# A change to a kernel

A Trainium2 kernel in raw Bass. Each change is traced through the code before it is run; then its result is given, and at the end why.

## The inputs

From the reference program:

~~~python
D_MODEL = 1024
BATCH = 1
SEQ = 256
DEPTH = 2
N_MIXERS = 3
D_FF = 2816
N_SUB = 3
EPS = 1e-6
A_HEADS = 8
A_DK = D_MODEL // A_HEADS
A_DV = D_MODEL // A_HEADS
A_CHUNK = 64
B_HEADS = 8
B_DH = D_MODEL // (2 * B_HEADS)
B_ROT = B_DH // 4
ROPE_THETA = 500000.0
Q_BLOCK = 128
C_WIDTH = 3
N_A = (DEPTH + 2) // N_MIXERS
N_B = (DEPTH + 1) // N_MIXERS
N_C = DEPTH // N_MIXERS
HEAD_DIM = 64
NSA_HEADS = 8
NSA_KV_GROUPS = 2
NSA_HPG = NSA_HEADS // NSA_KV_GROUPS
NSA_WIDTH = NSA_HEADS * HEAD_DIM
KV_WIDTH = NSA_KV_GROUPS * HEAD_DIM
CMP_BLOCK = 32
CMP_STRIDE = 16
CMP_HIDDEN = 128
SEL_BLOCK = 64
SEL_TOPK = 16
WINDOW = 512
GM_GROUPS = 8
GM_CHUNK = 128
GM_WIDTH = GM_GROUPS * HEAD_DIM
N_BRANCH = 2
ROPE_THETA_2 = 10000.0
NEG = -1e30
FORCE = 1e4
IN_SIZES = [NSA_WIDTH, 6 * KV_WIDTH, 3 * NSA_HEADS, 2 * GM_WIDTH, D_MODEL, D_MODEL]
IN_WIDTH = sum(IN_SIZES)
IN_SPLITS = np.cumsum(IN_SIZES)[:-1].tolist()
_drawn_inputs = setup_inputs
def setup_inputs(seed=0):
    out = dict(first_inputs(seed))
    for name, value in second_inputs(seed + 1).items():
        if name != "x":
            out[name + "_2"] = value
    return out
def setup_inputs(seed=0):
    import zlib
    import numpy as np
    out = dict(_drawn_inputs(seed))
    spreads = {}
    factors = {'a_onorm': 4.339,
     'b_qk_g': 5.111,
     'b_subln': 54.256,
     'cmp_pe_2': 52.242,
     'gm_ln_g_2': 61.268,
     'gm_ln_b_2': 69.567,
     'gm_bs_2': 46.308,
     'cmp_w1_2': 3.975,
     'cmp_w2_2': 3.597,
     'ffn_w_in_2': 3.253,
     'ffn_w_out_2': 3.278}
    for name, (base, spread) in spreads.items():
        noise = np.random.default_rng([zlib.crc32(name.encode()), seed]).standard_normal(out[name].shape)
        drawn = base * np.exp(spread * noise) if base else spread * noise
        out[name] = __import__('jax').numpy.asarray(drawn.astype(out[name].dtype))
    for name, factor in factors.items():
        out[name] = (out[name] * factor).astype(out[name].dtype)
    return out
~~~

## The kernel

This version passes the check below. Parts that the changes do not touch are left out, as marked.

~~~python
import math
from contextlib import ExitStack
import concourse.bass as bass
from concourse import mybir
F32 = mybir.dt.float32
F32R = mybir.dt.float32r
I32 = mybir.dt.int32
ACT = mybir.ActivationFunctionType
ALU = mybir.AluOpType
AX = mybir.AxisListType.X
P = 128
S = 256
NT = S // P
D = 1024
ND = D // P
# ... lines 16 to 19 left out
RING = 3
# ... lines 21 to 26 left out
NCMP = (S - 32) // 16 + 1
# ... lines 28 to 32 left out
C_ID = 0
C_ZERO = C_ID + P
C_CAUSAL = C_ZERO + P
C_TRIL = C_CAUSAL + P
NLEVEL = 7
C_LEVEL = C_TRIL + P
C_CMPM = C_LEVEL + NLEVEL * P
C_CMPN = C_CMPM + NT * NCMP
# ... lines 41 to 48 left out
def whole(order, width=512):
    return [(k0, lo, width) for lo in order for k0 in (0, 4)]
PIECES_A = whole((2 * D, D, 0, D + 512, 512, 3 * D, 2 * D + 512, 3 * D + 512)) + [
    (k0, 4 * D + lo, 512) for k0 in (0, 4) for lo in (0, 512)]
# ... lines 53 to 60 stand in the diff
    def next(self, sem, by=1):
        name = label(sem)
        self.n[name] = self.n.get(name, 0) + by
        per = self.per.get(name, 0) if self.i is not None else 0
        return self.i * per + self.n[name] if per else self.n[name]
    def enter(self, i, per):
        self.i, self.per, self.before = i, {label(s): k for s, k in per}, dict(self.n)
# ... lines 68 to 75 left out
def bc(ap, shape):
    return ap.broadcast_to(shape)
def build(nc, T, out, upto=99):
    with ExitStack() as ctx:
        def sb(name, shape, dt=F32):
            return ctx.enter_context(nc.sbuf_tensor(name, shape, dt))
        def sem(name):
            return ctx.enter_context(nc.semaphore(name))
        PY = ctx.enter_context(nc.psum_tensor("PY", [P, 4, 512], F32))
        GU = ctx.enter_context(nc.psum_tensor("GU", [P, 2, 512], F32))
        TM = ctx.enter_context(nc.psum_tensor("TM", [P, 2, 512], F32))
# ... lines 87 to 92 left out
        xn = sb("xn", [P, NT, D])
        xH = sb("xH", [P, ND, S], F32R)
        xL = sb("xL", [P, ND, S], F32R)
        lastH = sb("lastH", [P, PIECE], F32R)
        lastL = sb("lastL", [P, PIECE], F32R)
        hH = sb("hH", [P, 2, S], F32R)
        hL = sb("hL", [P, 2, S], F32R)
        sh = sb("sh", [P, 2, NT, CF])
        gB = sb("gB", [P, D])
# ... lines 102 to 108 stand in the diff
        cond = sb("cond", [P, D])
        vb = sb("vb", [P, P])
        hHt = sb("hHt", [P, 2, P], F32R)
# ... lines 112 to 133 left out
        ident = cst[:, C_ID:C_ID + P]
# ... lines 135 to 152 left out
        on_ = [M[:, n * D:(n + 1) * D] for n in range(NT)]
        v2_ = M[:, 0:512].rearrange("p (b t n) -> p b t n", b=2, t=NT)
# ... lines 155 to 176 stand in the diff
        y_ = shf.rearrange("p (t n) -> p t n", t=NT)
        sg_ = [ada[:, n, :].rearrange("p (t n) -> p t n", t=NT) for n in range(2)]
        vb2 = M[:, 12800:13312]
        pec = sb("pec", [P, 2])
# ... lines 181 to 189 left out
        st8 = sb("st8", [P, 4, 32])
        GUf = GU[:, :, :].rearrange("p b n -> p (b n)")
        PAf = PY[:, 0:2, :].rearrange("p b n -> p (b n)")
        PBf = PY[:, 2:4, :].rearrange("p b n -> p (b n)")
        TMf = TM[:, :, :].rearrange("p b n -> p (b n)")
# ... lines 195 to 198 left out
        s_raw = [sem(f"s_raw{i}") for i in range(RING)]
        s_high = sem("s_high")
        s_split = sem("s_split")
        s_eaten = sem("s_eaten")
# ... lines 203 to 217 left out
        s_y = sem("s_y")
# ... lines 219 to 222 left out
        s_xh = sem("s_xh")
        s_xl = sem("s_xl")
# ... lines 225 to 236 left out
        s_readA = sem("s_readA")
# ... lines 238 to 244 left out
        s_o = sem("s_o")
# ... lines 246 to 249 left out
        s_gm = sem("s_gm")
        s_gate = sem("s_gate")
        s_cmp = sem("s_cmp")
        s_hc = sem("s_hc")
        s_kc = sem("s_kc")
        s_wm = sem("s_wm")
        s_bnv = sem("s_bnv")
        s_bns = sem("s_bns")
        s_vn = sem("s_vn")
        s_sv = sem("s_sv")
        s_yb = sem("s_yb")
# ... lines 261 to 266 left out
        s_scored = sem("s_scored")
# ... lines 268 to 271 left out
        s_aT = sem("s_aT")
        s_merged = sem("s_merged")
        s_on = sem("s_on")
        s_ot = sem("s_ot")
# ... lines 276 to 287 left out
        def _(sp):
            t = Tally()
            def load(src, words=PIECE):
                slot = t.next("piece") % RING
                sp.wait_ge(s_split, t.next(s_split))
                for g in range(2):
                    half = slice(g * words // 2, (g + 1) * words // 2)
                    sp.dma_start(raw[:, slot, half], src[:, half]).then_inc(s_raw[slot], 16)
# ... lines 296 to 299 left out
            def gate_out(l, j):
                sp.wait_ge(s_grow, t.next(s_grow))
                n, rows = 3 * l + j, 2 if j == 0 else 1
                sp.dma_start(T["gates"][n:n + rows].rearrange("n (d p) -> (n d) p", p=P), gT[0:rows * ND, :]
                             ).then_inc(s_gd, 16)
            def gate_in(l, j):
                n = 3 * l + j
                sp.wait_ge(s_gd, 16 * (2 * l + 1 + j // 2))
                if n:
                    sp.wait_ge(s_x, NT * n)
                sp.dma_start(gB[:, :], T["gates"][n:n + 1].broadcast_to([P, D])).then_inc(s_gb, 16)
            def load_compression(i):
                sp.wait_ge(s_x, NT * (3 * i + 7))
                for k in range(2):
# ... lines 314 to 320 stand in the diff
                at = 0
                for n, (k0, lo, width) in enumerate(pieces):
# ... lines 323 to 333 left out
            def load_start(c, q):
                n = t.next("start")
                slot = n % START_RING
                if n > START_RING:
                    sp.wait_ge(s_startfree, n - START_RING)
                sp.dma_start(start_[slot], T["ada_t"][2 * c + q]).then_inc(s_start[slot], 16)
            def load_cond(k):
                sp.dma_start(cond[:, :], T["cond"][k:k + 1, :].broadcast_to([P, D])).then_inc(s_cond, 16)
            def load_ada(c, q):
                v = T["ada_t"].rearrange("(c q) p n -> q p c n", q=2)
                slot = t.next("ada") % ADA_RING
                sp.wait_ge(s_adafree, t.next(s_adafree))
                sp.dma_start(ada[:, slot, :], v[q, :, bass.ds(c, 1), :].rearrange("p c n -> p (c n)")
                             ).then_inc(s_ada[slot], 16)
            def late_constants():
                sp.dma_start(cst[:, P:C_END], T["table"][:, P:C_END]).then_inc(s_late, 16)
# ... lines 350 to 415 left out
        def _(act):
            t = Tally(done=RING)
            def cut(words=PIECE, early=0):
                slot, to = t.next("piece") % RING, t.next("weights") % RING
                act.wait_ge(s_raw[slot], t.next(s_raw[slot], 32))
                act.wait_ge(s_eaten, t.next(s_eaten) - early)
                act.activation(wH[:, to, 0:words], raw[:, slot, 0:words], ACT.Copy).then_inc(s_high, 1)
# ... lines 423 to 540 left out
            def evacuate(dst, src, func=ACT.Copy):
                act.wait_ge(s_eaten, t.next("done", 2))
                act.activation(dst, src, func).then_inc(s_readA, 1)
            def chained(instruction):
                instruction.then_inc(s_act, 1)
                act.wait_ge(s_act, t.next(s_act))
            def high_out(dst, src):
                act.wait_ge(s_ot, t.next(s_ot))
                act.activation(dst, src, ACT.Copy).then_inc(s_xh, 1)
# ... lines 550 to 605 left out
            def diff():
# ... lines 607 to 612 left out
                for c in range(4):
# ... lines 614 to 620 left out
                    dst = (qT if c < 2 else kT)[:, 4 * (c % 2):4 * (c % 2) + 4, :].rearrange("p h s -> p (h s)")
# ... lines 622 to 641 left out
            def turned(dst, src):
                act.wait_ge(s_ot, t.next(s_ot))
                act.activation(dst, src, ACT.Copy).then_inc(s_aT, 1)
            def nsa(l):
# ... lines 646 to 649 left out
                act.wait_ge(s_ot, t.next(s_ot))
                src = TMf.rearrange("p (j g q n two) -> p j two n g q", j=2, g=2, q=16, two=2)
# ... lines 652 to 656 left out
                ins.then_inc(s_aT, 1)
                cut()
                cut()
                act.wait_ge(s_eaten, t.next("done", 6))
                act.activation(gates.rearrange("p t h c b -> p t (h c b)"), GU[:, :, 256:280],
                               ACT.Sigmoid).then_inc(s_gate, 1)
                turned(qT2.rearrange("p h s -> p (h s)"), TMf)
                act.wait_ge(s_cmp, t.next(s_cmp))
# ... lines 665 to 673 stand in the diff
                evacuate(vg_, PY[:, 0:2, :], ACT.Gelu_apprx_tanh)
                act.wait_ge(s_bnv, t.next(s_bnv))
                act.activation(mv_[:, :, 1], mv_[:, :, 1], ACT.Sqrt).then_inc(s_bns, 1)
                turned(kT2.rearrange("p b g s -> p (b g s)"), TMf)
# ... lines 678 to 695 stand in the diff
                        act.activation(aT2[u % 2], TMf, ACT.Copy).then_inc(s_aT, 1)
                    else:
# ... lines 698 to 721 stand in the diff
            for i in range(NT):
                squares(i, True)
# ... lines 724 to 744 left out
        def _(dve):
            t = Tally(done=RING)
            def chained(instruction):
                instruction.then_inc(s_dve, 1)
                dve.wait_ge(s_dve, t.next(s_dve))
            def cut(words=PIECE):
                slot, to = t.next("piece") % RING, t.next("weights") % RING
                dve.wait_ge(s_high, t.next(s_high))
                dve.tensor_tensor(wL[:, to, 0:words], raw[:, slot, 0:words], wH[:, to, 0:words],
                                  ALU.subtract).then_inc(s_split, 1)
# ... lines 755 to 798 left out
            def chunk(c):
                ada_products(0)
                ada_products(1)
                ada_store(c, s_adafree, t.next(s_adafree, 2))
# ... lines 803 to 920 left out
            def low_out(dst, src, high):
                dve.wait_ge(s_xh, t.next(s_xh))
                dve.tensor_tensor(dst, src, high, ALU.subtract).then_inc(s_xl, 1)
# ... lines 924 to 1141 left out
            def gated(u, tile):
# ... lines 1143 to 1147 left out
                pairs = lambda a: a.rearrange("p (c h) -> p c h", c=2)
# ... lines 1149 to 1155 left out
            def nsa(l):
                cut()
                dve.wait_ge(s_eaten, t.next("done", 2))
# ... lines 1159 to 1164 left out
                keys_rotated(GU[:, :, 256:384], 0).then_inc(s_on, 1)
# ... lines 1166 to 1169 left out
                dve.wait_ge(s_eaten, t.next("done", 2))
# ... lines 1171 to 1186 left out
                keys_rotated(GU[:, :, 0:128], 1).then_inc(s_on, 1)
                dve.wait_ge(s_on, t.next(s_on))
                dve.sem_inc(s_readD, 1)
                cut()
# ... lines 1191 to 1197 stand in the diff
                               bc(cst[0:NCMP, C_CSIN:C_CSIN + 32].unsqueeze(1), shape),
                               kcd[0:NCMP, :, 0, 0:32], kcd[0:NCMP, :, 0, 32:64], [kct[0:NCMP, n] for n in range(4)]))
                dve.tensor_copy(kcd[0:NCMP, :, 1, :], kcd[0:NCMP, :, 0, :]).then_inc(s_kc, 1)
                dve.wait_ge(s_gm, 48 * (l - 1))
                dve.tensor_tensor(ws_, ws_, bc(cst[:, C_TRIL:C_TRIL + P].unsqueeze(1), [P, 8, P]),
                                  ALU.mult).then_inc(s_wm, 1)
                dve.wait_ge(s_readA, t.next(s_readA))
                for i in range(NT):
                    chained(dve.bn_stats(bn_[:, i, :], vg_[:, i, :]))
# ... lines 1207 to 1212 stand in the diff
                chained(dve.reciprocal(mv_[:, :, 1], mv_[:, :, 1]))
                for i in range(NT):
                    ins = dve.tensor_scalar(vg_[:, i, :], vg_[:, i, :], mv_[:, i, 0:1], mv_[:, i, 1:2],
                                            ALU.subtract, ALU.mult)
                chained(ins)
# ... lines 1218 to 1246 stand in the diff
                dve.tensor_tensor(pcf, pcf, spread(0), ALU.subtract).then_inc(s_cx, 1)
                mask_and_max(0, 0, PBf)
# ... lines 1249 to 1295 stand in the diff
            t.next(s_adafree, ADA_RING)
            dve.wait_ge(s_cs, 1)
# ... lines 1298 to 1334 left out
        def _(pe):
# ... lines 1336 to 1405 left out
            def ffn(l, j):
# ... lines 1407 to 1446 left out
                pe.wait_ge(s_split, t.next(s_split))
# ... lines 1448 to 1451 left out
                down_tile(1, downs, False).then_inc(s_eaten, 1)
                pe.wait_ge(s_hl, t.next(s_hl))
                down_last(1)
            def token_tile(bank, q, slot, i, width=512, tiles=(0, ND - 1)):
                for k in range(4):
                    d = 4 * q + k
                    a, b = slice(i * P, (i + 1) * P), slice(k * width, (k + 1) * width)
                    ins = times_three([bank], xH[:, d, a], xL[:, d, a], [wH[:, slot, b]], [wL[:, slot, b]],
                                      d == tiles[0], d == tiles[1])
                return ins
            def by_token(banks, q, width=512, tiles=(0, ND - 1)):
                slot = t.next("piece") % RING
                pe.wait_ge(s_split, t.next(s_split))
                token_tile(banks[0], q, slot, 0, width, tiles)
                token_tile(banks[1], q, slot, 1, width, tiles).then_inc(s_eaten, 1)
            def channel_part(banks, q, slot, ks):
                for k in ks:
                    d = 4 * q + k
                    for n in range(4):
                        w = slice(k * 512 + n * P, k * 512 + (n + 1) * P)
                        o = banks[:, n * S:(n + 1) * S]
                        pe.matmul(o, wH[:, slot, w], xH[:, d, :], start=(d == 0 and n % 2 == 0), stop=False,
                                  skip_group_check=True)
                        pe.matmul(o, wH[:, slot, w], xL[:, d, :], start=False, stop=False, skip_group_check=True)
                        ins = pe.matmul(o, wL[:, slot, w], xH[:, d, :], start=False, stop=(d == ND - 1),
                                        skip_group_check=True)
                return ins
            def by_channel(banks, q):
# ... lines 1480 to 1495 stand in the diff
                if n > 1:
                    pe.wait_ge(s_z, t.next(s_z))
                at = 9 * grp + n
                if at > 1:
                    pe.wait_ge(s_sel, at - 1)
                dst, kk, qq = (a.rearrange("p (h s) -> p h s", s=P) for a in (
# ... lines 1502 to 1508 left out
            def attend(grp):
# ... lines 1510 to 1515 left out
                ins.then_inc(s_o, 1)
            def turn_heads(grp, dst):
# ... lines 1518 to 1522 left out
                ins.then_inc(s_ot, 1)
            def hgrn():
                norm_and_first()
                B = [PY[:, i, :] for i in range(NT)]
# ... lines 1527 to 1597 left out
            def scores(u, tile, keys, heads, queries=qT, double=True):
                banks = (PAf if double and u % 2 else PBf).rearrange("p (m s) -> p m s", s=S)
                if u > double:
                    pe.wait_ge(s_scored, t.next(s_scored))
                for n, h in enumerate(heads):
                    for c in range(2):
                        r = slice(c * 64, (c + 1) * 64)
                        ins = pe.matmul(banks[:, 2 * c + n, 0:P * (tile + 1)], queries[r, h, tile * P:(tile + 1) * P],
                                        keys(h)[r, 0:P * (tile + 1)], start=True, stop=True)
                ins.then_inc(s_score, 1)
# ... lines 1608 to 1657 left out
            def turn_chunk(c):
# ... lines 1659 to 1667 left out
                ins.then_inc(s_ot, 1)
            def turn_tiles(dst, src):
                for d in range(4):
                    for i in range(NT):
                        ins = pe.transpose(dst[:, d * S + i * P:d * S + (i + 1) * P], src(i, d), ident)
                ins.then_inc(s_ot, 1)
            def nsa(l):
                norm_and_first()
                A, B = [GU[:, i, :] for i in range(NT)], [PY[:, i, :] for i in range(NT)]
                def chunk(banks, width=512):
                    for q in range(2):
                        by_token([b[:, 0:width] for b in banks], q, width)
# ... lines 1680 to 1685 left out
                pe.wait_ge(s_aT, t.next(s_aT))
# ... lines 1687 to 1693 left out
                ins.then_inc(s_cmp, 1)
                pe.wait_ge(s_readD, t.next(s_readD))
                chunk(B)
# ... lines 1697 to 1733 stand in the diff
                            r = slice(c * 64, (c + 1) * 64)
                            at = 64 * i + 16 * h
                            ins = pe.matmul(TM[:, c, at:at + NCMP], qT2[r, h, i * P:(i + 1) * P],
                                            kcT[r, h // 2, 0:NCMP], start=True, stop=True)
# ... lines 1738 to 1763 stand in the diff
                            dst = TMf[:, (2 * m + k) * P:(2 * m + k + 1) * P] if tile else \
# ... lines 1765 to 1802 stand in the diff
                if j != 1:
                    ffn(l, j)
                elif l == 0:
# ... lines 1806 to 1810 left out
def table():
    import numpy as np
    a = np.zeros((P, C_END), np.float32)
# ... lines 1814 to 1820 stand in the diff
                                                       & (p[:, None] // m % 2 == 0) & (p[None, :] // m % 2 == 1))
    ends = np.arange(NCMP) * 16 + 31
    token = np.arange(S)
    seen = (ends[None, :] <= token[:, None]).reshape(NT, P, NCMP).transpose(1, 0, 2).reshape(P, -1)
# ... lines 1825 to 1827 left out
    for at, f in ((C_COS, np.cos), (C_SIN, np.sin)):
        v = f((token.astype(np.float32)[:, None] * inv[None, :]).astype(np.float64))
        a[:, at:at + NT * 32] = v.reshape(NT, P, 32).transpose(1, 0, 2).reshape(P, -1)
    for at, f in ((C_CCOS, np.cos), (C_CSIN, np.sin)):
# ... lines 1832 to 1834 left out
_INS = ["x", "positions", "a_onorm", "b_qk_g", "b_lam", "b_subln", "cmp_w2_2", "gm_ln_g_2", "gm_ln_b_2",
        "final_g_2"]
def kernel(**inputs):
# ... lines 1838 to 1842 left out
    given = {name: _np.ascontiguousarray(inputs[name]) for name in _INS}
    array = lambda name: _np.asarray(inputs[name])
# ... lines 1845 to 1852 left out
    def packed(w, pieces):
        rows = w.reshape(ND, P, -1)
# ... lines 1855 to 1860 left out
    for name in "ab":
        given[name + "_w"] = packed(_np.concatenate([array(name + "_w_in")[0], array(name + "_w_out")[0]], axis=1),
                                    PIECES_A if name == "a" else PIECES_B)
    given["c_w"] = _np.stack([packed(_np.concatenate(
        [array("mix_w_in_2")[i], _np.concatenate([array("proj_a_2")[i], array("proj_b_2")[i]]), array("w_out_2")[i]],
# ... lines 1866 to 1872 stand in the diff
    tensors["gates"] = nc.dram_tensor("gates", (12, D), F32, kind="Internal").ap()
    out = nc.dram_tensor("out", (1, S, D), F32, kind="ExternalOutput").ap()
# ... lines 1875 to 1877 left out
~~~

## The check

Each version is built for the chip and then run in the instruction-level simulator with its race detector on. The run must end, and the outputs must be finite and agree with the reference within bounds. A version can fail by a data race, a semaphore race, a deadlock, NaN or inf, wrong values, a read of memory that it has not written, or a refusal by the build. The simulator fills memory that was never written with NaN and refuses most reads of bytes that still belong to an earlier tile.

## Change 1, to the kernel above

~~~diff
--- before.py
+++ after.py
@@ -53,8 +53,8 @@
 PIECES_B = whole([h * 512 for h in range(6)]) + whole([3 * D + h * 512 for h in range(2)])
 C_IN, C_OUT = 4376, 4376 + D
 PIECES_C = (whole((512, 0)) + whole((1024,), 280) + whole((1816, 1304, 2328, 2840, 3352, 3864))
-            + [(k0, C_IN + h * 512, 512) for h in range(2) for k0 in (0, 4)]
-            + [(k0, C_OUT + h * 512, 512) for k0 in (0, 4) for h in range(2)])
+            + [(k0, C_IN + h * 512, 512) for k0 in (4, 0) for h in (1, 0)]
+            + [(k0, C_OUT + h * 512, 512) for k0 in (4, 0) for h in range(2)])
 class Tally:
     def __init__(self, **credits):
         self.n, self.i, self.per = dict(credits), None, {}
@@ -102,7 +102,10 @@
         cst = sb("cst", [P, C_END])
         M = sb("M", [P, ARENA])
         w2_ = sb("w2_", [P, 2, 64])
-        hc_ = sb("hc_", [P, 2, 32])
+        hc_ = sb("hc_", [P, 32])
+        hcv = sb("hcv", [P, 2, 64])
+        vcb = sb("vcb", [P, 2, P])
+        pcs = sb("pcs", [P, NT * 4 * 64])
         vec = sb("vec", [P, P + 4 * MODS + 64])
         cols, bT, peT = vec[:, 0:P], vec[:, P:P + 4 * MODS], vec[:, P + 4 * MODS:]
         mod = sb("mod", [P, 4 * MODS])
@@ -155,22 +158,20 @@
         qT2 = M[:, 512:1536].rearrange("p (h s) -> p h s", s=S)
         kT2 = M[:, 1536:2560].rearrange("p (b g s) -> p b g s", b=2, g=2)
         kcT = M[:, 2560:2592].rearrange("p (g n) -> p g n", g=2)
-        vc_ = M[:, 2592:2720].rearrange("p (g n) -> p g n", g=2)
         gates = M[:, 2720:2768].rearrange("p (t h c b) -> p t h c b", t=NT, h=4, c=2)
-        pc_ = M[:, 2768:3008].rearrange("p (c m n) -> p c m n", c=2, n=NCMP)
-        pcf = M[:, 2768:3008].rearrange("p (m n) -> p m n", n=NCMP)
+        pc_ = pcs[:, :].rearrange("p (t h c n) -> p t h c n", t=NT, h=4, c=2)[:, :, :, :, 0:NCMP]
+        pcf = pcs[:, :].rearrange("p (m n) -> p m n", n=32)[:, :, 0:NCMP]
+        hcv_ = hcv[:, :, :].rearrange("p g (c n) -> p g c n", c=2)[:, :, :, 0:NCMP]
         kd_ = M[:, 3072:4096].rearrange("p (b t g c n) -> p b t g c n", b=2, t=NT, g=2, c=2)
         cT_ = M[:, 4096:4096 + 544].rearrange("p (j n w) -> p j n w", j=2, n=8)
         w1_ = [M[:, 5120:7168], M[:, 8192:10240]]
         rt_ = M[:, 7168:8192]
         a2_ = [M[:, n:n + D].rearrange("p (m s) -> p m s", s=S) for n in (3072, 4096)]
         aT2 = [M[:, n:n + D] for n in (5120, 6144)]
-        yo_ = M[:, 7168:8192].rearrange("p (t n) -> p t n", t=NT)
-        u_ = M[:, 8192:9216].rearrange("p (t n) -> p t n", t=NT)
+        u_ = M[:, 7168:8192].rearrange("p (t n) -> p t n", t=NT)
         vg_ = M[:, 9216:10240].rearrange("p (t n) -> p t n", t=NT)
         ws_ = M[:, 10240:11264].rearrange("p (g s) -> p g s", s=P)
-        wsT = M[:, 11264:12288]
-        yT = wsT
+        yT = M[:, 11264:12288]
         ln_ = M[:, 12288:13312].rearrange("p (a n) -> p a n", a=2)
         cd_ = xn[:, 0, :].rearrange("p (t m c n) -> p t m c n", t=NT, m=4, c=2)
         qr_ = xn[:, 1, :].rearrange("p (t n) -> p t n", t=NT)
@@ -314,7 +315,7 @@
                     sp.dma_start(w1_[k], T["cmp_w1"][i, k]).then_inc(s_w1, 16)
                 sp.dma_start(w2_[:, :, :], T["cmp_w2_2"][i].rearrange("j f d -> f j d")).then_inc(s_w1, 16)
             def load_spatial(i):
-                sp.dma_start(ws_, T["gm_ws"][i].rearrange("t (g s) -> t g s", s=P)).then_inc(s_gm, 16)
+                sp.dma_start(ws_, T["gm_ws"][i].rearrange("s (g t) -> s g t", t=P)).then_inc(s_gm, 16)
                 for k, name in enumerate(("gm_ln_g_2", "gm_ln_b_2")):
                     sp.dma_start(ln_[:, k, :], T[name][i].unsqueeze(0).broadcast_to([P, 512])).then_inc(s_gm, 16)
             def load_mixer(w, pieces, l):
@@ -665,9 +666,11 @@
                 t.next(s_cmp, 3)
                 for k in range(2):
                     chained(act.activation(pec[:, k:k + 1], PY[:, 2, 64 * k + 32:64 * k + 33], ACT.Copy))
-                    ins = act.activation(hc_[:, k, 0:2 * NCMP].rearrange("p (g n) -> p g n", g=2),
-                                         PY[:, 2, 64 * k:64 * k + 32].rearrange("p (g n) -> p g n", g=2)[:, :, 0:NCMP],
-                                         ACT.Silu, bias=pec[:, k:k + 1])
+                hidden_ = lambda k: PY[:, 2, 64 * k:64 * k + 32].rearrange("p (g n) -> p g n", g=2)[:, :, 0:NCMP]
+                act.activation(hc_[:, 0:2 * NCMP].rearrange("p (g n) -> p g n", g=2), hidden_(0), ACT.Silu,
+                               bias=pec[:, 0:1])
+                for c in range(2):
+                    ins = act.activation(hcv_[:, :, c, :], hidden_(1), ACT.Silu, bias=pec[:, 1:2])
                 ins.then_inc(s_hc, 1)
                 cut()
                 cut()
@@ -678,18 +681,15 @@
                 cut()
                 cut()
                 evacuate(u_, GU[:, :, :], ACT.Gelu_apprx_tanh)
-                turned(wsT, TMf)
-                cut()
-                cut()
-                turned(yT, PBf)
+                cut()
                 act.wait_ge(s_cx, t.next(s_cx))
                 act.activation(pcf, pcf, ACT.Exp).then_inc(s_ce, 1)
                 exponentials(0, P)
-                evacuate(sg_[0][:, :, 0:512], PY[:, 0:2, :], ACT.Sigmoid)
-                cut()
-                for i in range(NT):
-                    turned(xn[0:NCMP, i, :], TMf[0:NCMP])
-                gates_out = {2: sg_[0][:, :, 512:D], 4: sg_[1][:, :, 0:512], 6: sg_[1][:, :, 512:D]}
+                cut()
+                turned(xn[0:32 + NCMP, 0, :], TMf[0:32 + NCMP])
+                turned(yT, GUf)
+                gates_out = {0: sg_[0][:, :, 0:512], 2: sg_[0][:, :, 512:D], 4: sg_[1][:, :, 0:512],
+                             6: sg_[1][:, :, 512:D]}
                 for u in range(8):
                     act.wait_ge(s_at, t.next(s_at))
                     if u // 4:
@@ -698,24 +698,22 @@
                         act.activation(aT2[u % 2][:, 0:512], TM[:, u % 2, :], ACT.Copy).then_inc(s_aT, 1)
                     if u < 7:
                         exponentials(u + 1, P * ((u + 1) // 4 + 1))
-                    if u in gates_out:
+                    if u == 6:
+                        act.wait_ge(s_eaten, t.next("done", 2))
+                        act.activation(xH[:, 4:8, :].rearrange("p d s -> p (d s)"), yT, ACT.Copy).then_inc(s_xh, 1)
+                        act.activation(gates_out[u], PY[:, 0:2, :], ACT.Sigmoid).then_inc(s_readA, 1)
+                    elif u in gates_out:
                         evacuate(gates_out[u], PY[:, 0:2, :], ACT.Sigmoid)
-                    if 1 <= u <= 6:
+                    if u < 7:
                         cut()
-                    if u == 6:
-                        act.activation(xH[:, 4:8, :].rearrange("p d s -> p (d s)"), yT, ACT.Copy).then_inc(s_xh, 1)
-                    if u == 4:
-                        act.wait_ge(s_o, t.next(s_o))
-                        act.activation(yo_[:, 0, :], GU[:, 0, :], ACT.Copy).then_inc(s_readA, 1)
-                act.wait_ge(s_o, t.next(s_o))
-                act.activation(yo_[:, 1, :], GU[:, 1, :], ACT.Copy).then_inc(s_readA, 1)
-                high_out(xH[:, 0:4, :].rearrange("p d s -> p (d s)"), PBf)
-                cut()
-                cut()
-                high_out(xH[:, 0:4, :].rearrange("p d s -> p (d s)"), GUf)
+                act.wait_ge(s_o, t.next(s_o, 2))
+                act.activation(xH[:, 0:4, :].rearrange("p d s -> p (d s)"), GUf, ACT.Copy).then_inc(s_xh, 1)
+                cut()
                 cut()
                 cut()
                 high_out(xH[:, 4:8, :].rearrange("p d s -> p (d s)"), TMf)
+                cut()
+                high_out(xH[:, 0:4, :].rearrange("p d s -> p (d s)"), TMf)
                 cut()
                 t.next("done", 8)
             condition()
@@ -1191,7 +1189,10 @@
                 cut()
                 dve.wait_ge(s_cmp, t.next(s_cmp, 2))
                 kv = PY[0:NCMP, 3, 0:256].rearrange("p (m n) -> p m n", n=64)
-                dve.tensor_copy(vc_[0:NCMP], kv[:, 2:4, :])
+                for c in range(2):
+                    r = slice(32 * c, 32 * c + NCMP)
+                    dve.tensor_copy(vcb[r, :, c * 64:(c + 1) * 64],
+                                    PY[r, 3, 128:256].rearrange("p (g n) -> p g n", n=64))
                 shape = [NCMP, 2, 32]
                 chained(rotate(kv[:, 0:2, 0:32], kv[:, 0:2, 32:64],
                                bc(cst[0:NCMP, C_CCOS:C_CCOS + 32].unsqueeze(1), shape),
@@ -1207,6 +1208,9 @@
                 for i in range(NT):
                     chained(dve.bn_aggr(mv_[:, i, :], bn_[:, i, :]))
                 dve.tensor_scalar(mv_[:, :, 1], mv_[:, :, 1], EPS, None, ALU.add).then_inc(s_bnv, 1)
+                dve.wait_ge(s_cmp, t.next(s_cmp))
+                dve.tensor_copy(kcT[:, :, 0:NCMP], PY[:, 2, 0:32].rearrange("p (g n) -> p g n", g=2)[:, :, 0:NCMP]
+                                ).then_inc(s_kc, 1)
                 cut()
                 cut()
                 dve.wait_ge(s_bns, t.next(s_bns))
@@ -1218,29 +1222,13 @@
                 chained(dve.tensor_tensor(vg_, vg_, bc(ln_[:, 0:1, :], [P, NT, 512]), ALU.mult))
                 dve.tensor_tensor(vg_, vg_, bc(ln_[:, 1:2, :], [P, NT, 512]), ALU.add).then_inc(s_vn, 1)
                 dve.wait_ge(s_cmp, t.next(s_cmp))
-                dve.tensor_copy(kcT[:, :, 0:NCMP], PY[:, 2, 0:32].rearrange("p (g n) -> p g n", g=2)[:, :, 0:NCMP]
-                                ).then_inc(s_kc, 1)
-                cut()
-                dve.wait_ge(s_sv, t.next(s_sv))
-                y4, u4, p4 = (a.rearrange("p t (g n) -> p t g n", n=64) for a in (y_, u_, PY[:, 2:4, :]))
-                at = 2 * ND + 12 * ND + (l - 2) * 8
-                chained(dve.tensor_tensor(y4, p4, bc(cols[:, at:at + 8].unsqueeze(1).unsqueeze(3), [P, NT, 8, 64]),
-                                          ALU.add))
-                dve.tensor_tensor(y4, y4, u4, ALU.mult).then_inc(s_yb, 1)
-                cut()
-                dve.wait_ge(s_cmp, t.next(s_cmp))
+                masked = lambda at, i, shape: bc(cst[:, at + i * NCMP:at + (i + 1) * NCMP].unsqueeze(1), shape)
                 for c in range(2):
                     for i in range(NT):
-                        ins = dve.tensor_scalar(pc_[:, c, 4 * i:4 * i + 4, :],
-                                                TM[:, c, 64 * i:64 * i + 64].rearrange("p (m n) -> p m n", n=16
-                                                                                       )[:, :, 0:NCMP],
-                                                0.125, None, ALU.mult)
-                chained(ins)
-                masked = lambda at, i: bc(cst[:, at + i * NCMP:at + (i + 1) * NCMP].unsqueeze(1), [P, 4, NCMP])
-                for c in range(2):
-                    for i in range(NT):
-                        ins = dve.tensor_tensor(pc_[:, c, 4 * i:4 * i + 4, :], pc_[:, c, 4 * i:4 * i + 4, :],
-                                                masked(C_CMPN, i), ALU.add)
+                        ins = dve.scalar_tensor_tensor(
+                            pc_[:, i, :, c, :],
+                            TM[:, c, 64 * i:64 * i + 64].rearrange("p (m n) -> p m n", n=16)[:, :, 0:NCMP],
+                            0.125, masked(C_CMPN, i, [P, 4, NCMP]), ALU.mult, ALU.add)
                 chained(ins)
                 spread = lambda k: bc(st8[:, k, 0:16].unsqueeze(2), [P, 16, NCMP])
                 chained(dve.tensor_reduce(st8[:, 0, 0:16], pcf, AX, ALU.max))
@@ -1249,47 +1237,67 @@
                 dve.wait_ge(s_ce, t.next(s_ce))
                 chained(dve.tensor_reduce(st8[:, 1, 0:16], pcf, AX, ALU.add))
                 chained(dve.reciprocal(st8[:, 2, 0:16], st8[:, 1, 0:16]))
-                for c in range(2):
-                    view = lambda k: st8[:, k, 8 * c:8 * c + 8].rearrange("p (t h) -> p t h", t=NT)
-                    ins = dve.tensor_tensor(view(3), view(2), gates[:, :, :, c, 0], ALU.mult)
-                chained(ins)
+                chained(dve.tensor_tensor(st8[:, 3, 0:16], st8[:, 2, 0:16],
+                                          gates.rearrange("p t h c b -> p (t h c) b")[:, :, 0], ALU.mult))
                 chained(dve.tensor_tensor(pcf, pcf, spread(3), ALU.mult))
-                for c in range(2):
-                    for i in range(NT):
-                        ins = dve.tensor_tensor(pc_[:, c, 4 * i:4 * i + 4, :], pc_[:, c, 4 * i:4 * i + 4, :],
-                                                masked(C_CMPM, i), ALU.mult)
+                for i in range(NT):
+                    half = pcf[:, 8 * i:8 * i + 8, :]
+                    ins = dve.tensor_tensor(half, half, masked(C_CMPM, i, [P, 8, NCMP]), ALU.mult)
                 ins.then_inc(s_pc, 1)
                 cut()
+                dve.wait_ge(s_sv, t.next(s_sv))
+                y4, u4 = (a.rearrange("p t (g n) -> p t g n", n=64) for a in (y_, u_))
+                p4 = GUf.rearrange("p (g t n) -> p t g n", t=NT, n=64)
+                at = 2 * ND + 12 * ND + (l - 2) * 8
+                chained(dve.tensor_tensor(y4, p4, bc(cols[:, at:at + 8].unsqueeze(1).unsqueeze(3), [P, NT, 8, 64]),
+                                          ALU.add))
+                dve.tensor_tensor(y4, y4, u4, ALU.mult).then_inc(s_yb, 1)
                 for u in range(8):
                     gated(u, u // 4)
                     if u < 7:
                         mask_and_max(u + 1, (u + 1) // 4, PBf)
-                    if u > 1:
                         cut()
                 t.next(s_at, 2)
                 low_out(xL[:, 4:8, :].rearrange("p d s -> p (d s)"), yT, xH[:, 4:8, :].rearrange("p d s -> p (d s)"))
-                low_out(xL[:, 0:4, :].rearrange("p d s -> p (d s)"), PBf, xH[:, 0:4, :].rearrange("p d s -> p (d s)"))
-                cut()
-                for h in range(2):
+                def second(h):
+                    for i in range(NT):
+                        chained(dve.tensor_tensor(y_[:, i, :], PY[:, 2 * i + 1 - h, :],
+                                                  sg_[1][:, i, h * 512:(h + 1) * 512], ALU.mult))
+                def merged(h):
                     cols_h = slice(h * 512, (h + 1) * 512)
-                    dve.wait_ge(s_eaten, t.next("done", 14 if h == 0 else 2))
-                    dve.tensor_tensor(xn[:, :, cols_h], (TM if h else GU)[:, :, :], sg_[0][:, :, cols_h], ALU.mult)
-                    for i in range(NT):
-                        ins = dve.tensor_tensor(y_[:, i, :], PY[:, 2 * i + h, :], sg_[1][:, i, cols_h], ALU.mult)
-                    chained(ins)
+                    chained(dve.tensor_tensor(xn[:, :, cols_h], (TM if h else GU)[:, :, :], sg_[0][:, :, cols_h],
+                                              ALU.mult))
                     dve.tensor_tensor(xn[:, :, cols_h], xn[:, :, cols_h], y_, ALU.add).then_inc(s_merged, 1)
-                    cut()
+                def low_half(h, src):
                     d = slice(4 * h, 4 * h + 4)
-                    low_out(xL[:, d, :].rearrange("p d s -> p (d s)"), TMf if h else GUf,
-                            xH[:, d, :].rearrange("p d s -> p (d s)"))
-                    cut()
-                t.next(s_readA, 7)
+                    low_out(xL[:, d, :].rearrange("p d s -> p (d s)"), src, xH[:, d, :].rearrange("p d s -> p (d s)"))
+                dve.wait_ge(s_eaten, t.next("done", 13))
+                second(1)
+                low_half(0, GUf)
+                cut()
+                cut()
+                dve.wait_ge(s_eaten, t.next("done", 2))
+                merged(1)
+                dve.wait_ge(s_merged, t.next(s_merged))
+                second(0)
+                low_half(1, TMf)
+                cut()
+                dve.wait_ge(s_eaten, t.next("done", 1))
+                merged(0)
+                cut()
+                low_half(0, TMf)
+                cut()
+                t.next(s_merged)
+                t.next(s_readA, 5)
             def out_norm(tile):
                 by_head = lambda a: a.rearrange("p (g n) -> p g n", n=P)
                 head_norm(by_head(GUf), 8, P, by_head(on_[tile]), by_head(xn[:, 0, :]))
                 dve.sem_inc(s_readD, 1)
                 dve.tensor_tensor(by_head(on_[tile]), by_head(on_[tile]), bc(vb2[:, P:2 * P].unsqueeze(1),
                                   [P, 8, P]), ALU.mult).then_inc(s_on, 1)
+            chained(dve.memset(hcv[:, :, :], 0.0))
+            chained(dve.memset(vcb[:, :, :], 0.0))
+            chained(dve.memset(pcs[:, :], 0.0))
             dve.memset(ones[:, :], 1.0).then_inc(s_ones, 1)
             dve.sem_inc(s_split, RING)
             dve.sem_inc(s_adafree, ADA_RING)
@@ -1480,16 +1488,16 @@
                 slot = t.next("piece") % RING
                 pe.wait_ge(s_split, t.next(s_split))
                 channel_part(banks, q, slot, range(4)).then_inc(s_eaten, 1)
-            def project(q, h):
-                by_token([PY[:, 2 * i + h, :] for i in range(NT)], q)
-            def project_last(q):
+            def project(q, h, tiles=(0, ND - 1)):
+                by_token([PY[:, 2 * i + h, :] for i in range(NT)], q, 512, tiles)
+            def project_last(q, tiles=(0, ND - 1)):
                 slots = [t.next("piece") % RING for _ in range(2)]
                 for i in range(NT):
                     for h in range(2):
                         if i == 0:
                             pe.wait_ge(s_split, t.next(s_split))
                         token_tile(PY[:, 2 * i + 1, :] if q is None else PY[:, 2 * i + h, :], h if q is None else q,
-                                   slots[h], i).then_inc(s_eaten if i else s_y, 1)
+                                   slots[h], i, 512, tiles).then_inc(s_eaten if i else s_y, 1)
             def gram(grp, n):
                 if n == 0:
                     pe.wait_ge(s_first, t.next(s_first))
@@ -1697,37 +1705,24 @@
                 pe.wait_ge(s_hc, t.next(s_hc))
                 for j in range(2):
                     for g in range(2):
+                        rows = 32 + NCMP if j else NCMP
+                        given = hcv[:, g, 0:rows] if j else hc_[:, g * NCMP:(g + 1) * NCMP]
                         m = 2 * j + g
-                        ins = pe.matmul(PY[0:NCMP, 3, m * 64:(m + 1) * 64], hc_[:, j, g * NCMP:(g + 1) * NCMP],
-                                        w2_[:, j, :], start=True, stop=True)
+                        ins = pe.matmul(PY[0:rows, 3, m * 64:(m + 1) * 64], given, w2_[:, j, :], start=True, stop=True)
                 ins.then_inc(s_cmp, 1)
                 pe.wait_ge(s_on, t.next(s_on))
                 pe.wait_ge(s_aT, t.next(s_aT))
                 turn_tiles(TMf, lambda i, m: kd_[:, m // 2, i, m % 2].rearrange("p c n -> p (c n)"))
                 pe.wait_ge(s_readD, t.next(s_readD))
-                chunk(A)
+                by_token(A, 0)
                 pe.wait_ge(s_kc, t.next(s_kc))
                 for g in range(2):
                     ins = pe.transpose(PY[:, 2, g * 16:g * 16 + NCMP],
                                        kcd[0:NCMP, g].rearrange("p c n -> p (c n)"), ident[0:NCMP, 0:NCMP])
                 ins.then_inc(s_cmp, 1)
-                pe.wait_ge(s_wm, t.next(s_wm))
-                pe.wait_ge(s_aT, t.next(s_aT))
-                for g in range(8):
-                    ins = pe.transpose(TMf[:, g * P:(g + 1) * P], ws_[:, g, :], ident)
-                ins.then_inc(s_ot, 1)
-                pe.wait_ge(s_vn, t.next(s_vn))
+                by_token(A, 1)
                 pe.wait_ge(s_kc, t.next(s_kc))
                 pe.wait_ge(s_aT, t.next(s_aT))
-                for g in range(8):
-                    for i in range(NT):
-                        ins = pe.matmul(PY[:, 2 + i, g * 64:(g + 1) * 64], wsT[:, g * P:(g + 1) * P],
-                                        vg_[:, i, g * 64:(g + 1) * 64], start=True, stop=True)
-                ins.then_inc(s_sv, 1)
-                pe.wait_ge(s_readA, t.next(s_readA))
-                by_token(B, 0)
-                pe.wait_ge(s_yb, t.next(s_yb))
-                turn_tiles(PBf, lambda i, d: y_[:, i, d * P:(d + 1) * P])
                 for i in range(NT):
                     for h in range(4):
                         for c in range(2):
@@ -1738,26 +1733,40 @@
                 ins.then_inc(s_cmp, 1)
                 keys = lambda u: (lambda h: kT2[:, u % 2, u // 2 % 2, :])
                 pairs = lambda u: (u // 2 % 2 * 2, u // 2 % 2 * 2 + 1)
-                pe.wait_ge(s_aT, t.next(s_aT))
-                scores(0, 0, keys(0), pairs(0), qT2, False)
-                by_token(B, 1)
+                following = lambda u: scores(u, u // 4, keys(u), pairs(u), qT2, False)
+                following(0)
+                pe.wait_ge(s_readA, t.next(s_readA))
+                by_token(B, 0)
+                pe.wait_ge(s_wm, t.next(s_wm))
+                pe.wait_ge(s_vn, t.next(s_vn))
+                pe.wait_ge(s_readA, t.next(s_readA))
+                for g in range(8):
+                    ins = pe.matmul(GU[:, g // 4, g % 4 * P:(g % 4 + 1) * P].rearrange("p (t n) -> p t n", t=NT),
+                                    ws_[:, g, :], vg_[:, :, g * 64:(g + 1) * 64], start=True, stop=True)
+                ins.then_inc(s_sv, 1)
                 pe.wait_ge(s_pc, t.next(s_pc))
-                for i in range(NT):
-                    if i:
-                        pe.wait_ge(s_aT, t.next(s_aT))
-                    for h in range(8):
-                        ins = pe.transpose(TMf[0:NCMP, h * P:(h + 1) * P], pc_[:, h % 2, 4 * i + h // 2, :], ident)
-                    ins.then_inc(s_ot, 1)
-                pe.wait_ge(s_readA, t.next(s_readA))
-                pe.wait_ge(s_aT, t.next(s_aT))
-                for i in range(NT):
-                    for h in range(8):
-                        pe.matmul(GU[:, i, h * 64:(h + 1) * 64], xn[0:NCMP, i, h * P:(h + 1) * P],
-                                  vc_[0:NCMP, h // 4, :], start=(h == 0), stop=False, skip_group_check=True)
+                for h in range(4):
+                    for i in range(NT):
+                        at = (4 * i + h) * 64
+                        ins = pe.transpose(TMf[0:32 + NCMP, h * S + i * P:h * S + (i + 1) * P],
+                                           pcs[:, at:at + 32 + NCMP], ident)
+                ins.then_inc(s_ot, 1)
+                slot = t.next("piece") % RING
+                pe.wait_ge(s_split, t.next(s_split))
+                token_tile(B[0], 1, slot, 0)
+                pe.wait_ge(s_yb, t.next(s_yb))
+                turn_tiles(GUf, lambda i, d: y_[:, i, d * P:(d + 1) * P])
+                def compressed_out():
+                    pe.wait_ge(s_aT, t.next(s_aT))
+                    for g in range(2):
+                        pe.matmul(GU[:, g, :], vcb[0:32 + NCMP, g, :], xn[0:32 + NCMP, 0, g * 512:(g + 1) * 512],
+                                  start=True, stop=False, skip_group_check=True)
                 for u in range(8):
                     tile, g, b = u // 4, u // 2 % 2, u % 2
                     if u < 7:
-                        scores(u + 1, (u + 1) // 4, keys(u + 1), pairs(u + 1), qT2, False)
+                        following(u + 1)
+                    if u == 0:
+                        pe.wait_ge(s_aT, t.next(s_aT))
                     pe.wait_ge(s_a, t.next(s_a))
                     for m in range(4):
                         for k in range(tile + 1):
@@ -1765,38 +1774,44 @@
                                 TM[:, u % 2, m * P:(m + 1) * P]
                             ins = pe.transpose(dst, a2_[u % 2][:, m, k * P:(k + 1) * P], ident)
                     ins.then_inc(s_at, 1)
-                    if 1 <= u <= 6:
+                    if u == 0:
+                        token_tile(B[1], 1, slot, 1).then_inc(s_eaten, 1)
+                        compressed_out()
+                    elif u < 7:
                         if u % 2:
                             pe.wait_ge(s_readA, t.next(s_readA))
                         by_token(B, (u + 1) % 2)
+                    else:
+                        pe.wait_ge(s_scored, t.next(s_scored))
+                        pe.wait_ge(s_readA, t.next(s_readA))
+                        pe.wait_ge(s_xl, t.next(s_xl))
+                        by_token([PY[:, 0, :], PY[:, 2, :]], 1, tiles=(4, 7))
                     pe.wait_ge(s_aT, t.next(s_aT))
-                    for m in range(4):
-                        h = 2 * (2 * g + m % 2) + m // 2
-                        for k in range(tile + 1):
-                            n = m * (tile + 1) + k
-                            ins = pe.matmul(GU[:, tile, h * 64:(h + 1) * 64], aT2[u % 2][:, n * P:(n + 1) * P],
-                                            v2_[:, b, k, g * 64:(g + 1) * 64], start=False,
-                                            stop=(b == 1 and k == tile), skip_group_check=True)
+                    weights = aT2[u % 2][:, 0:4 * (tile + 1) * P].rearrange("p (c n k q) -> p c n k q", c=2, n=2, q=P)
+                    for k in range(tile + 1):
+                        for c in range(2):
+                            r = slice(c * 64, (c + 1) * 64)
+                            dst = GU[r, g, :].rearrange("p (n s) -> p n s", n=2)[:, :, tile * P:(tile + 1) * P]
+                            ins = pe.matmul(dst, v2_[:, b, k, g * 64:(g + 1) * 64], weights[:, c, :, k, :],
+                                            start=False, stop=(b == 1 and k == tile), skip_group_check=True)
                     if u % 4 == 3:
                         ins.then_inc(s_o, 1)
-                pe.wait_ge(s_scored, t.next(s_scored))
-                pe.wait_ge(s_readA, t.next(s_readA, 3))
-                turn_tiles(PBf, lambda i, d: yo_[:, i, d * P:(d + 1) * P])
-                pe.wait_ge(s_xl, t.next(s_xl, 2))
-                halves = [[PY[:, 2 * i + h, :] for i in range(NT)] for h in range(2)]
-                by_token(A, 0, tiles=(0, 3))
-                by_token(halves[0], 1, tiles=(4, 7))
+                by_token([PY[:, 1, :], PY[:, 3, :]], 1, tiles=(4, 7))
+                pe.wait_ge(s_xl, t.next(s_xl))
                 by_token([TM[:, i, :] for i in range(NT)], 0, tiles=(0, 3))
-                pe.wait_ge(s_merged, t.next(s_merged))
-                turn_tiles(GUf, lambda i, d: xn[:, i, d * P:(d + 1) * P])
-                by_token(halves[1], 1, tiles=(4, 7))
-                pe.wait_ge(s_xl, t.next(s_xl))
-                project(0, 0)
+                slot = t.next("piece") % RING
+                pe.wait_ge(s_split, t.next(s_split))
+                token_tile(GU[:, 0, :], 0, slot, 0, tiles=(0, 3))
                 pe.wait_ge(s_merged, t.next(s_merged))
                 turn_tiles(TMf, lambda i, d: xn[:, i, (4 + d) * P:(5 + d) * P])
-                project(0, 1)
+                token_tile(GU[:, 1, :], 0, slot, 1, tiles=(0, 3)).then_inc(s_eaten, 1)
                 pe.wait_ge(s_xl, t.next(s_xl))
-                project_last(1)
+                project(1, 0, (4, 3))
+                pe.wait_ge(s_merged, t.next(s_merged))
+                turn_tiles(TMf, lambda i, d: xn[:, i, d * P:(d + 1) * P])
+                project(1, 1, (4, 3))
+                pe.wait_ge(s_xl, t.next(s_xl))
+                project_last(0, (4, 3))
             pe.sem_inc(s_eaten, RING)
             pe.wait_ge(s_const, N_CONST * 16)
             for l, j in PHASES:
@@ -1814,7 +1829,7 @@
     p = np.arange(P)
     a[:, C_ID:C_ID + P] = np.eye(P)
     a[:, C_CAUSAL:C_CAUSAL + P] = np.where(p[None, :] <= p[:, None], 0.0, NEG)
-    a[:, C_TRIL:C_TRIL + P] = p[None, :] <= p[:, None]
+    a[:, C_TRIL:C_TRIL + P] = p[:, None] <= p[None, :]
     for n in range(NLEVEL):
         m = 1 << n
         a[:, C_LEVEL + n * P:C_LEVEL + (n + 1) * P] = ((p[:, None] // (2 * m) == p[None, :] // (2 * m))
@@ -1866,7 +1881,7 @@
         axis=1), PIECES_C) for i in range(2)])
     given["cmp_w1"] = _np.ascontiguousarray(array("cmp_w1_2").reshape(2, 2, 16, P, P).transpose(0, 1, 3, 2, 4)).reshape(
         2, 2, P, PIECE)
-    given["gm_ws"] = _np.ascontiguousarray(array("gm_ws_2").transpose(0, 2, 1, 3)).reshape(2, P, D)
+    given["gm_ws"] = _np.ascontiguousarray(array("gm_ws_2").transpose(0, 3, 1, 2)).reshape(2, P, D)
     for name, a in given.items():
         arrays[f"in_{name}"] = a
         tensors[name] = nc.dram_tensor(f"in_{name}", a.shape, mybir.dt.from_np(a.dtype), kind="ExternalInput").ap()
~~~

### Trace

1. The diff, in order.
   - PIECES_C: the last eight pieces are reordered.
   - Buffers: `hc_` shrinks; `hcv`, `vcb`, `pcs` are new; `u_` moves to M 7168:8192; `yo_` and `wsT` go.
   - `load_spatial`, the C_TRIL table and the `gm_ws` host layout are transposed.
   - ACT `nsa`: hidden activations, `turned` calls, `gates_out` and `cut()` places change.
   - DVE `nsa`: value copy, `kcT`, compressed scores, spatial gate and merge tail change; three memsets appear at the start.
   - PE: `project` and `project_last` gain tiles; `nsa` is reordered; attention output becomes channel-major in GU.

2. Piece order. Rows k0=4 belong to proj_b and k0=0 to proj_a. The new order is (4,h1),(4,h0),(0,h1),(0,h0). PE runs q=1 into PY 0/2, q=1 into PY 1/3, q=0 into TM, then q=0 into GU. DVE's `second(h)` reads `PY[:, 2 * i + 1 - h, :]`, so h=1 reads PY 0/2. `merged(1)` reads TM and `merged(0)` GU. The output pieces run q=1 first, matching `project(1, 0, (4, 3))`. Consistent.

3. Compressed values. Is any zero padding unwritten? `hcv[:, g, 0:47]` has data at 0:15 and 32:47, and zeros between from the chained memset. The matmul therefore fills PY rows 0:47. `vcb` takes rows 0:15 into columns 0:64 and 32:47 into 64:128, the rest zero. `pcs[:, at:at + 47]` has the same form, and 15:32 is never overwritten. The transpose fills TMf[0:47], and `xn[0:47, 0]` is copied whole. No unwritten byte is read.

4. Index order. `pc_` is (t,h,c,n), and `gates` flattens as (t h c), equal to m in `pcf`. `scalar_tensor_tensor` takes one PSUM tensor (TM) and one SBUF tensor, within the Trainium skill's PSUM page limit of one PSUM tensor input for VectorE. Attention: columns of `aT2` are (c n k q); for tile 0, 2·2·1·128=512, for tile 1, 1024. Output row c*64+e at GU bank g, column n*256+s, is head 2(2g+n)+c, the old formula. `compressed_out` starts both banks over all 128 partitions, and later matmuls use start=False. Correct.

5. Spatial. `ws_` is [s,g,t], masked with s<=t, used as the stationary operand: out[t]. GU column g*128+t*64+n agrees with `"p (g t n) -> p t g n"`. Whether a left-out line also reads C_TRIL cannot be seen; nothing is rested on it.

6. Handshakes in `nsa`. s_aT: ACT gives the left-out one, qT2, kT2, xn, yT, then eight. PE takes the matching left-out one, kd, the compressed scores, u=0, `compressed_out`, then eight. s_readA: ACT gives vg, u, and four gates (6). PE takes two, then u=1,3,5, then u=7 (6); DVE takes 1 plus `t.next(s_readA, 5)`. s_xh and s_xl are four each. s_merged is two, with DVE taking one and skipping one. All close.

7. Buffer reuse in the tail. xH[4:8] is overwritten at u=6 after `t.next("done", 2)`, which reaches piece 18, the last reader. `high_out` of TMf into xH[4:8] follows a cut that waits for piece 21, past the PY pieces 19 and 20. GU[:,0] is written at piece 22 after the second s_xl, which follows both reads of GUf. These orders hold.

8. Weight pieces on PE. PIECES_C has 18+8=26. From chunk A (pieces 9 and 10) old PE used 2 (A) + 2 (B) + 6 (u=1..6) + 4 + 2 + 2 = 18. New PE: A0, A1, B0, the split B piece, six for u=1..6, u=7, PY 1/3, TM, GU, two `project`, two `project_last` = 18. Unchanged; each waits once on s_split.

9. ACT cuts in the changed stretch. Old: 2 after `turned(wsT, TMf)`, 1 after the `sg_[0]` evacuation, 6 for `1 <= u <= 6`, tail 2+2+1=5; total 14. New: 1 before s_cx, 1 after `exponentials(0, P)`, 7 for `u < 7`, tail 1+2+1+1=5; total 14. Unchanged.

10. DVE cuts in the same stretch. Old: 1 after the kcT copy, 1 after s_yb, 1 after s_pc, 6 for `if u > 1:` (u=2..7), 1 after the PBf `low_out`, and two per h, 4; total 14. New: the one after s_kc and the one after s_yb are removed; 1 after s_pc; the loop's `cut()` now stands under `if u < 7:` beside `mask_and_max`, so u=0..6 gives 7; tail two after `low_half(0, GUf)`, one after `low_half(1, TMf)`, one after `merged(0)`, one after `low_half(0, TMf)`, 5. Total 13. Could a cut be hidden in another hunk? The kcT hunk adds three lines, none a cut, and its `cut()` pair is context; the value hunk adds none. The header's 67 new lines are accounted for with exactly these cuts. One is missing.

11. Does the old balance have slack that covers it? Each ACT cut consumes a load through s_raw, each DVE cut one s_high, and each PE piece one s_split. The loads are the piece lists. An extra old DVE cut would wait for an s_high that never comes, so old counts matched. New DVE makes one split too few per `nsa`.

12. Follow it. Number the pieces so that DVE enters the stretch with 12 cut. After s_pc it cuts 13; u=0..6 give 14..20; the tail gives 21, 22, 23, 24, 25. PE: u=1 uses 13, u=6 uses 18, u=7 uses 19, PY 1/3 uses 20, TM 21 after the second s_xl, GU 22, `project` 23 and 24. Each arrives in time. In `project_last(0, (4, 3))`, i=0, h=0 waits for split 25 and runs; h=1 waits for split 26. DVE has left `nsa` without making it.

13. Could the DVE code that follows supply it? Its first lines are left out. A cut there belonging to the next phase could release PE at this point, but every later piece would then be one behind, and after the second `nsa` two behind. The total of s_split increments stays below what PE awaits, so some final wait cannot be met. The omission is static and holds on every schedule.

14. Weighing. Layout, masks, zero padding and the other semaphores trace clean on the printed lines. The unbalanced `cut()` on DVE leaves PE waiting on s_split for a piece ACT has already rounded, most likely at the last output piece of the first `nsa`. No race or value fault was found ahead of it. The forecast is a hang.

Verdict before the run: it deadlocks (chance of passing: 6 in 100).

### Result

The version deadlocked.

~~~text
DeadlockException: Deadlock detected!
simulate(): machine quiescent with 24 timeline(s) still parked — deadlock:
  core 0 I-10615: parked on SemWait { wait: SyncWait { sync_type: semaphore, id: 108, ant_name: Some("s_split"), wait_mode: sem_ge_imm, wait_value: Some(232), wait_reg: None }, receive_overhead_ns: 12 }
  core 0 I-12923: parked on SemWait { wait: SyncWait { sync_type: semaphore, id: 96, ant_name: Some("barrier_Pool_Activation_PE_DVE_SP_gather"), wait_mode: sem_ge_imm, wait_value: Some(4), wait_reg: None }, receive_overhead_ns: 8 }
  core 0 I-13000: parked on SemWait { wait: SyncWait { sync_type: semaphore, id: 108, ant_name: Some("s_split"), wait_mode: sem_ge_reg, wait_value: None, wait_reg: Some("SP_tmp_912") }, receive_overhead_ns: 0 }
  core 0 I-2437: parked on SemWait { wait: SyncWait { sync_type: semaphore, id: 133, ant_name: Some("s_modf0"), wait_mode: sem_ge_imm, wait_value: Some(35), wait_reg: None }, receive_overhead_ns: 8 }
[cut]
~~~

## Trying a fix

Step 10 found it: DVE's `nsa` lost one `cut()`. I-10615, parked on `s_split` at least 232, is likely step 12's PE wait. The repair must supply that split; after `s_vn`, near the removed one, no later DVE cut comes later.

~~~diff
--- before.py
+++ after.py
@@ -1222,4 +1222,5 @@
                 chained(dve.tensor_tensor(vg_, vg_, bc(ln_[:, 0:1, :], [P, NT, 512]), ALU.mult))
                 dve.tensor_tensor(vg_, vg_, bc(ln_[:, 1:2, :], [P, NT, 512]), ALU.add).then_inc(s_vn, 1)
+                cut()
                 dve.wait_ge(s_cmp, t.next(s_cmp))
                 masked = lambda at, i, shape: bc(cst[:, at + i * NCMP:at + (i + 1) * NCMP].unsqueeze(1), shape)
~~~

DVE now makes 14 cuts, as ACT does and PE awaits. The added cut takes piece 13, which ACT rounds before `s_cx`; the loop's cuts become 15 to 21, each matching the ACT cut of the same u, and the tail ends at 26. No cycle appears on the printed lines. The risk is a fault hidden behind the hang, such as a left-out reader of C_TRIL or a wrong value in the reordered tail. Chance of passing: 83 in 100.

The patched version passed the check.

The run confirms that one more `cut()` per `nsa` closes the hang, and that no second fault stops the check; the patched version was not run on a chip. It cures the fault. It gives up one removal of the change: DVE again waits for piece 13's `s_high` before the compressed scores. By the counts, a `cut()` after `s_yb` would serve too; no run tried it.

## Why change 1 failed

The rule comes from the code: in `nsa` each weight piece needs one DVE `cut()`, the printed per-piece source of `.then_inc(s_split, 1)`. Before the change, 14 DVE cuts met 14 ACT cuts in the stretch and protected these waits. A chip (not run) would hang as well, since the same semaphore waits are emitted; the Trainium skill's "Debugging Trainium Hangs" lists unsatisfiable semaphore waits as a cause.

The trace in hindsight. The forecast of a hang was right, and by the right cause. Step 10 decided it: 14 cuts before, 13 after. Steps 8 and 9 hold too on a recount: 18 pieces on PE and 14 cuts on ACT.

Step 14 placed the stop "most likely" in the first `nsa`; that rested on left-out lines, and the result does not settle it. Nor does it settle that I-10615 is step 12's wait, which the try called likely: the count from which PE starts on `s_split` and the piece lists of some other phases are in left-out lines, so the value 232 cannot be tied to a piece. The runs do settle that no later cut makes up the shortage, and that the lines the trace called clean pass the check: the patched version differs from the failing one only by the one `cut()`.

To carry over. When a change moves per-piece helper calls such as `cut()` among blocks and loops on several engines, count the calls per engine before and after, loop trips included, and compare them with the pieces that PE consumes.
